# A change to a kernel

A Trainium2 kernel in raw Bass. Each change is traced through the code before it is run; then its result is given, and at the end why.

## The inputs

From the reference program:

~~~python
D_MODEL = 1024
BATCH = 1
SEQ = 256
DEPTH = 4
GRID_W = 64
CTX_LEN = 256
N_MIXERS = 3
EPS = 1e-6
NEG_INF = -1e30
ROPE_BASE = 10000.0
ADA_STD = 0.02
A_HEADS = 16
A_KV_HEADS = 4
A_HEAD_DIM = 64
A_WINDOW = 128
A_BLOCK = 128
A_WIDTH = A_HEADS * A_HEAD_DIM
A_KV_WIDTH = A_KV_HEADS * A_HEAD_DIM
A_IN = 2 * A_WIDTH + 2 * A_KV_WIDTH
B_HEADS = 8
B_NOPE = 128
B_ROPE = 64
B_VDIM = 128
B_Q_RANK = 256
B_KV_RANK = 128
B_BLOCK = 128
B_WIDTH = B_HEADS * B_VDIM
B_IN = B_Q_RANK + B_KV_RANK + B_ROPE + B_WIDTH
C_HEADS = 4
C_QK_DIM = 128
C_V_DIM = 256
C_QK_WIDTH = C_HEADS * C_QK_DIM
C_WIDTH = C_HEADS * C_V_DIM
C_CONV = 5
C_CHUNK = 128
C_IN = 2 * C_QK_WIDTH + 3 * C_WIDTH + 4 * C_HEADS
F_BIAS = 3.0
DEPTH_2 = 1
ATTN_HEADS = 8
ATTN_HD = 64
ATTN_WIDTH = ATTN_HEADS * ATTN_HD
DILATED_PATTERNS = ((128, 1), (512, 4), (2048, 16))
ATTN_BLOCK = 128
DN_HEADS = 4
DN_KD = 128
DN_VD = 128
DN_QK_WIDTH = DN_HEADS * DN_KD
DN_V_WIDTH = DN_HEADS * DN_VD
CONV_K = 4
DN_CHUNK = 64
def setup_inputs(seed=0):
    out = dict(first_inputs(seed))
    for name, value in second_inputs(seed + 1).items():
        if name != "x":
            out[name + "_2"] = value
    return out
def setup_inputs(seed=0):
    import zlib
    import numpy as np
    out = dict(_drawn_inputs(seed))
    spreads = {}
    factors = {'l0_sink': 8.0,
     'l1_g_qa': 3.266,
     'l3_sink': 8.0,
     'norm1_w_2': 4.444,
     'dt_bias_2': 4.01,
     'dn_norm_w_2': 7.798,
     'b_router_2': 64.0,
     'b1_2': 64.0,
     'b2_2': 64.0,
     'norm2_w_2': 8.0}
    for name, (base, spread) in spreads.items():
        noise = np.random.default_rng([zlib.crc32(name.encode()), seed]).standard_normal(out[name].shape)
        drawn = base * np.exp(spread * noise) if base else spread * noise
        out[name] = jnp.asarray(drawn.astype(out[name].dtype))
    for name, factor in factors.items():
        out[name] = (out[name] * factor).astype(out[name].dtype)
    return out
~~~

## The kernel

This version passes the check below. Parts that the changes do not touch are left out, as marked.

~~~python
from contextlib import ExitStack
import concourse.bass as bass
from concourse import mybir
F32 = mybir.dt.float32
I32 = mybir.dt.int32
U32 = mybir.dt.uint32
ALU = mybir.AluOpType
ACT = mybir.ActivationFunctionType
AX = mybir.AxisListType.X
P = 128
D = 1024
KT = D // P
LAT = 256
CTX = 256
TOK = LAT + CTX
TT = TOK // P
CH = 512
SLOTS = 3
# ... lines 19 to 22 left out
        self.sem, self.base = sem, 0
    def at(self, n):
        return self.base + n
    def passed(self, n):
        self.base += n
class Chain:
    def __init__(self, sem):
        self.sem, self.n = sem, 0
# ... lines 31 to 36 left out
class WeightStream:
    def __init__(self, slots, landed, used):
        self.slots, self.landed, self.used = slots, landed, used
        self.chunks, self.first, self.issued = [], {}, 0
    def add(self, name, w, cuts=None):
        self.first[name] = len(self.chunks)
# ... lines 43 to 47 left out
    def view(self, n):
        src, kt = self.chunks[n]
# ... lines 50 to 60 left out
def constant_tables():
# ... lines 62 to 67 left out
    pick = [(h, s) for h in range(2) for s in range(2)] + [(h, 2) for h in range(2)]
# ... lines 69 to 101 left out
    at, n = {}, 0
    for k, v in tabs.items():
        at[k] = (n, n + v.shape[1])
# ... lines 105 to 115 left out
def layers_and_experts_kernel(nc, t, consts_at, out):
    ctx = ExitStack()
    with ctx:
        def sb(name, shape, dt=F32):
            return ctx.enter_context(nc.sbuf_tensor(name, shape, dt))
        def sem(name):
            return Signal(ctx.enter_context(nc.semaphore(name)))
        XT = sb("XT", [P, KT, TOK])
        HT = sb("HT", [P, KT, TOK])
        RING_N = SLOTS * KT * CH
        ARENA_N = 22656
        BIG = sb("BIG", [P, RING_N + ARENA_N])
# ... lines 128 to 137 left out
        SM = sb("SM", [P, 720])
# ... lines 139 to 143 left out
            def take(self, *shape):
                n = 1
                for s in shape:
                    n *= s
                v = BIG[:, RING_N + self.at:RING_N + self.at + n]
                self.at += n
                assert self.at <= ARENA_N, self.at
                names = "abcd"[:len(shape)]
                return v.rearrange(f"p ({' '.join(names)}) -> p {' '.join(names)}",
                                   **dict(zip(names, shape))) if len(shape) > 1 else v
        YT = BIG[:, RING_N:RING_N + KT * TOK].rearrange("p (k t) -> p k t", k=KT)
        SQ = BIG[:, RING_N + KT * TOK:RING_N + 2 * KT * TOK].rearrange("p (k t) -> p k t", k=KT)
        PS = ctx.enter_context(nc.psum_tensor("PS", [P, 8, 512], F32))
# ... lines 157 to 159 left out
        ident, ones = const("ident"), const("ones")
# ... lines 161 to 212 left out
        S = {n: sem(n) for n in names}
        def at(name, n):
            return S[name].sem, S[name].at(n)
        def tile_signals(ends):
            said, n = [], 0
            for chunk in ends:
                n += chunk is None
                said.append(at("tile_ready", n) if chunk is None else (chunk_used.sem, chunk + 1))
# ... lines 221 to 252 left out
            def take(self, dve, j):
                l, c, _ = self.job[j]
                dve.wait_ge(*at("columns_ready", j + 1))
                bias = col("b_ada_2" if l == 4 else f"l{l}_b_ada")[:, 4 * c:4 * c + 4]
                nc.vector.tensor_tensor(modulation(l)[:, 4 * c:4 * c + 4, :].rearrange("p (h q) s -> p h q s", h=2), self.turned(j),
                                        bias.rearrange("p (h q) -> p h q", h=2).unsqueeze(3).to_broadcast([P, 2, 2, 1 if l == 4 else 2]),
                                        ALU.add).then_inc(
                    S["columns_taken"].sem, 1)
            def passed(self):
                for n in ("rows_copied", "columns_ready", "columns_taken"):
                    S[n].passed(len(self.job))
# ... lines 264 to 266 left out
        def square(act, k, tok, sq):
            nc.scalar.activation(sq[:, k, tok], XT[:, k, tok], ACT.Square).then_inc(S["squares_ready"].sem, 1)
# ... lines 269 to 273 left out
        def root(act, sums, tok, nth=0):
            act.wait_ge(*at("square_sum_ready", nth + 1))
            nc.scalar.activation(RMS[:, tok], sums, ACT.Sqrt, bias=const("eps"), scale=1.0 / D).then_inc(S["rms_ready"].sem, 1)
# ... lines 277 to 279 left out
        def residual(dve, tok):
            for k in range(KT):
                dve_chain.link(dve, nc.vector.tensor_tensor(YT[:, k, tok], YT[:, k, tok], RSTD[:, tok], ALU.mult))
                nc.vector.tensor_tensor(XT[:, k, tok], YT[:, k, tok], XT[:, k, tok], ALU.add).then_inc(S["residual_ready"].sem, 1)
        def norm_vector(dve, l, g_pre, streams, pending=False, part=0):
# ... lines 285 to 287 left out
            for tok in (LATENT, CONTEXT)[:streams]:
# ... lines 289 to 292 left out
                for k in range(KT):
                    nc.vector.tensor_tensor(HT[:, k, tok], XT[:, k, tok], RSTD[:, tok], ALU.mult).then_inc(S["normed_ready"].sem, 1)
# ... lines 295 to 307 left out
        def first_tiles(pe, pending, tiles, product):
            if pending:
                nc.tensor.matmul(PS[:, 6, 0:LAT], ones, SQ[:, 0, CONTEXT], start=True, stop=True).then_inc(
# ... lines 311 to 330 left out
        tok0, _, vec_rows = arena.take(TT, D), arena.take(KT * TOK), arena.take(3, P)
        early = consts_at["eps"][1]
        mods = Modulations(modulation_chunks(0, 0, 4), arena.take(256), 7)
        with nc.Block() as block:
            @block.sync
            def _(sp):
                sp.dma_start(vec_rows, t["vector_rows"].rearrange("r p n -> p r n")).then_inc(S["vectors_loaded"].sem, 16)
                sp.dma_start(CONST[:, 0:early], t["consts"][:, 0:early]).then_inc(S["consts_loaded"].sem, 16)
                sp.dma_start(tok0[:, 0:2, :], t["x"].rearrange("o (a p) d -> p (o a) d", p=P)).then_inc(S["tokens_loaded"].sem, 16)
                sp.dma_start(tok0[:, 2:4, :], t["ctx"].rearrange("o (a p) d -> p (o a) d", p=P)).then_inc(S["tokens_loaded"].sem, 16)
                ws.load_until(sp, 1)
                sp.dma_start(BC[:], t["broadcast_row"].partition_broadcast(P)).then_inc(S["late_loaded"].sem, 16)
                sp.dma_start(CONST[:, early:], t["consts"][:, early:]).then_inc(S["late_loaded"].sem, 16)
                ws.load_until(sp, mods.end)
            @block.gpsimd
            def _(pool):
                nc.gpsimd.memset(COND[:], 0.0).then_inc(S["a_ready"].sem, 1)
            @block.tensor
            def _(pe):
# ... lines 350 to 365 left out
                pe.wait_ge(*at("late_loaded", 32))
# ... lines 367 to 381 left out
            def _(dve):
                for k in range(KT):
                    dve.wait_ge(*at("transposed", k + 1))
                    nc.vector.tensor_copy(XT[:, k, :], PS[:, k % 6, :]).then_inc(S["transposed_taken"].sem, 1)
                inverse(dve, ALL)
                dve.wait_ge(*at("cond_ready", 1))
                for j in range(len(mods.job)):
                    mods.take(dve, j)
# ... lines 390 to 399 left out
        def project_out(l, ot, streams):
            first = ws.first[f"l{l}_w_out"]
# ... lines 402 to 404 left out
            with nc.Block() as block:
                @block.sync
                def _(sp):
                    ws.load_until(sp, first + 2)
                @block.tensor
                def _(pe):
                    def sum_tiles():
                        pe.wait_ge(*at("c_ready", 1))
                        nc.tensor.matmul(PS[:, 4, 0:LAT], ones, SQ[:, 0, LATENT], start=True, stop=True).then_inc(
                            S["square_sum_ready"].sem, 1)
                    for j, (s, m) in enumerate(tiles):
                        if s == 0 and m % 4 == 0:
                            ws.wait(pe, first + m // 4)
# ... lines 418 to 491 left out
        def attention(units, scale, score, value, mask_of, sink, gate, together=True, mods=None):
# ... lines 493 to 507 left out
            with nc.Block() as block:
                @block.sync
                def _(sp):
                    ws.load_until(sp, mods.end if mods else ws.done)
# ... lines 512 to 590 left out
                def _(dve):
# ... lines 592 to 622 left out
                    def gates(i):
                        dve.wait_ge(*at("heads_ready", i + 1))
                        o, z, src = gate(units[i], heads_at(i))
                        if z is None:
                            nc.vector.tensor_copy(o, src).then_inc(S["heads_taken"].sem, 1)
                        else:
                            nc.vector.tensor_tensor(o, src, z, ALU.mult).then_inc(S["heads_taken"].sem, 1)
# ... lines 630 to 649 left out
        def window_layer(i, need_ctx):
            w_in = f"l{i}_w_in"
            first = ws.first[w_in]
# ... lines 653 to 663 left out
            last = [j + 1 == len(tiles) or tiles[j + 1][2] != x[2] for j, x in enumerate(tiles)]
            done, n_plain = tile_signals([first + x[2] if e else None for x, e in zip(tiles, last)])
            roped = [j for j, x in enumerate(tiles) if x[0] in "qk"]
            with nc.Block() as block:
                @block.sync
                def _(sp):
                    ws.load_until(sp, first + 5)
                @block.tensor
                def _(pe):
# ... lines 673 to 681 left out
                    ws.wait(pe, first)
                    first_tiles(pe, pending, [(j, qtok // LAT, done[j]) for j in range(4)], latent_or_context)
                    for j, (kind, m, c, x, tok) in enumerate(tiles):
                        if j >= 4:
                            if tiles[j - 1][2] != c:
                                ws.wait(pe, first + c)
# ... lines 688 to 701 left out
                def _(act):
                    norm_scalar(act, i, 2, pending)
                    for j, (kind, m, c, x, tok) in enumerate(tiles):
                        act.wait_ge(*done[j])
                        dst = {"q": qt, "k": kt_, "v": v, "z": zt}[kind][:, m, 0:tok]
                        nc.scalar.activation(dst, PS[:, j % 4, 0:tok], ACT.Silu if kind == "z" else ACT.Copy).then_inc(
                            S["tile_taken"].sem, 1)
                @block.vector
                def _(dve):
                    norm_vector(dve, i, f"l{i}_g_pre", 2, pending)
                    for n, j in enumerate(roped):
                        kind, m, _, _, _ = tiles[j]
                        dve.wait_ge(*at("tile_taken", j + 1))
                        rope_turn(dve, (qt if kind == "q" else kt_)[:, m, :], n, tmp)
                    for h in range(4):
                        src = kt_[64 * (h % 2):64 * (h % 2) + 64, h // 2, :]
                        dve_chain.add(nc.vector.tensor_copy(keys[0:64, h, :], src))
                        dve_chain.add(nc.vector.tensor_copy(keys[64:128, h, :], src))
# ... lines 720 to 725 left out
            def score(h, u, k, out):
                half = slice(64 * h, 64 * h + 64)
# ... lines 728 to 741 left out
        def latent_layer():
# ... lines 743 to 754 left out
            last = [j + 1 == len(tiles) or tiles[j + 1][2] != x[2] for j, x in enumerate(tiles)]
            done, n_plain = tile_signals([x[2] if e else None for x, e in zip(tiles, last)])
            roped = [j for j, x in enumerate(tiles) if x[0] in ("kpe", "qr")]
            with nc.Block() as block:
                @block.sync
                def _(sp):
                    ws.load_until(sp, c_ukv + 1)
# ... lines 762 to 820 left out
                def _(act):
                    norm_scalar(act, 1, 2, True)
                    for j, (kind, m, c) in enumerate(tiles):
                        act.wait_ge(*done[j])
                        o = PS[:, j % 4, :]
                        dst = {"low": lowrank[:, m % 3, :], "kpe": kpe, "z": zt[:, m, :], "qr": qr[:, m % 4, :], "qn": qn[:, m, :],
# ... lines 827 to 833 left out
                        nc.scalar.activation(dst, o, ACT.Silu if kind == "z" else ACT.Copy).then_inc(S["tile_taken"].sem, 1)
# ... lines 835 to 858 left out
            def score(h, u, k, out):
                head, q, half = 2 * u[0] + h, slice(u[1] * P, (u[1] + 1) * P), slice(64 * h, 64 * h + 64)
# ... lines 861 to 881 left out
        def memory_layer():
            H, DV = 4, 256
# ... lines 884 to 898 left out
            def take(*shape):
                n = 1
                for x in shape:
                    n *= x
                v = SM[:, small[0]:small[0] + n]
                small[0] += n
                names = "abcd"[:len(shape)]
                return v if len(shape) == 1 else v.rearrange(f"p ({' '.join(names)}) -> p {' '.join(names)}",
                                                             **dict(zip(names, shape)))
# ... lines 908 to 918 left out
            last = [j + 1 == len(tiles) or tiles[j + 1][2] != x[2] for j, x in enumerate(tiles)]
            done, n_plain = tile_signals([c_in + x[2] if e else None for x, e in zip(tiles, last)])
            with nc.Block() as block:
                @block.sync
                def _(sp):
                    ws.load_until(sp, c_in + 7)
                @block.gpsimd
                def _(pool):
                    pool.wait_ge(*at("h_ready", 2 * KT))
                    nc.gpsimd.memset(raw[:, :, :, 0:2], 0.0)
                    nc.gpsimd.memset(raw[:, :, :, LAT + 2:LAT + 4], 0.0).then_inc(S["a_ready"].sem, 1)
                    nc.gpsimd.memset(va[:, :, :, DV:DV + 1], 1.0)
# ... lines 931 to 963 left out
                def _(act):
                    norm_scalar(act, 2, 2, True)
                    for j, (kind, m, c) in enumerate(tiles):
# ... lines 967 to 970 left out
                        if kind == "qk":
                            dst, o = raw[:, m, :, 2:LAT + 2], o.rearrange("p (s t) -> p s t", s=2)
                        elif kind == "v":
                            dst, o = va[:, m[1], 2 * m[0]:2 * m[0] + 2, 0:DV], o.rearrange("p (h v) -> p h v", h=2)
                        else:
                            dst = og[:, m[1], m[0] * CH:(m[0] + 1) * CH]
                        nc.scalar.activation(dst, o, ACT.Sigmoid if kind == "o" else ACT.Copy).then_inc(S["tile_taken"].sem, 1)
# ... lines 978 to 1023 left out
            with nc.Block() as block:
                @block.sync
                def _(sp):
                    ws.load_until(sp, z_in)
                @block.tensor
                def _(pe):
# ... lines 1030 to 1034 left out
                    nc.tensor.matmul(PS[:, 0, 16:32], const("from"), f[:, 16:32], start=True, stop=True)
                    nc.tensor.matmul(PS[:, 0, 32:64], ones, f, start=True, stop=True).then_inc(S["c_ready"].sem, 1)
# ... lines 1037 to 1131 left out
            with nc.Block() as block:
                @block.sync
                def _(sp):
                    ws.load_until(sp, z_in)
# ... lines 1136 to 1218 left out
                def _(dve):
# ... lines 1220 to 1228 left out
                    def combine(i):
# ... lines 1230 to 1233 left out
                        src = PS[:, 7, 0:DV]
                        fresh = first_at[(n, h)] == i
                        if j > 0:
                            x = inter[:, i % 2, 0:DV]
                            dve_chain.link(dve, nc.vector.tensor_tensor(x, src, x, ALU.add))
                            src = x
                        if fresh:
                            nc.vector.tensor_scalar(w, src, r, None, ALU.mult).then_inc(S["heads_taken"].sem, 1)
                        else:
                            nc.vector.scalar_tensor_tensor(w, src, r, w, ALU.mult, ALU.add).then_inc(S["heads_taken"].sem, 1)
# ... lines 1244 to 1288 left out
                def _(sp):
                    ws.load_until(sp, ws.done)
# ... lines 1291 to 1328 left out
                def _(pe):
                    for k in range(KT):
                        pe.wait_ge(*at("b_ready", TT * (k // 2 + 1)))
                        if k >= 4:
                            pe.wait_ge(*at("transposed_taken", k - 3))
                        for n in range(TT):
                            ins = nc.tensor.transpose(PS[:, k % 4, n * P:(n + 1) * P], hs[:, n, k // 2, k % 2 * P:k % 2 * P + P], ident)
                        ins.then_inc(S["transposed"].sem, 1)
            for n, k in (("a_ready", TT), ("b_ready", 16), ("squares_ready", 16 - len(shared)), ("inverse_ready", 1), ("rstd_ready", 1),
                         ("scaled_ready", KT), ("transposed", KT), ("transposed_taken", KT)):
                S[n].passed(k)
            project_out(2, ot, 2)
        memory_layer()
# ... lines 1342 to 1354 stand in the diff
        def hybrid_mixer():
            H = 4
            a = Arena()
            aq, ak, av = a.take(4, LAT), a.take(4, LAT), a.take(2, CH)
# ... lines 1359 to 1361 left out
            mixed = HT[:, :, 0:LAT]
            c_in = ws.first["w_in_2"]
            taps = col("conv_w_2").rearrange("p (j k) -> p j k", j=4)
            small = [0]
            def take(*shape):
                n = 1
                for x in shape:
                    n *= x
                v = SM[:, small[0]:small[0] + n]
                small[0] += n
                names = "abcd"[:len(shape)]
                return v if len(shape) == 1 else v.rearrange(f"p ({' '.join(names)}) -> p {' '.join(names)}",
                                                             **dict(zip(names, shape)))
# ... lines 1375 to 1394 left out
            last = [j + 1 == len(tiles) or tiles[j + 1][2] != x[2] for j, x in enumerate(tiles)]
            done, n_plain = tile_signals([c_in + x[2] if e else None for x, e in zip(tiles, last)])
            with nc.Block() as block:
                @block.sync
                def _(sp):
                    ws.load_until(sp, c_in + 6)
                @block.gpsimd
                def _(pool):
                    nc.gpsimd.memset(raw[:, :, 0:3], 0.0).then_inc(S["a_ready"].sem, 1)
                @block.tensor
                def _(pe):
                    for j, (kind, m, c) in enumerate(tiles):
# ... lines 1407 to 1424 left out
                        if 4 <= j < 12:
# ... lines 1426 to 1429 left out
                            nc.tensor.matmul(PS[:, 4 + k % 2, 0:LAT], ones, sq8[:, k, :], start=True, stop=True).then_inc(
# ... lines 1431 to 1441 left out
                def _(act):
                    norm_scalar(act, 4, 1)
                    act.wait_ge(*at("a_ready", 1))
                    for j, (kind, m, c) in enumerate(tiles):
                        act.wait_ge(*done[j])
                        o = PS[:, j % 4, :]
                        dst, o = {"aq": (aq[:, m % 4, :], o[:, 0:LAT]), "ak": (ak[:, m % 4, :], o[:, 0:LAT]),
                                  "qkv": (raw[:, m, 3:LAT + 3], o[:, 0:LAT]), "ba": (ba, o[:, 0:16].rearrange("p (a n) -> p a n", a=2))}[kind]
                        nc.scalar.copy(dst, o).then_inc(S["tile_taken"].sem, 1)
# ... lines 1451 to 1511 left out
            with nc.Block() as block:
                @block.sync
                def _(sp):
                    ws.load_until(sp, c_in + 7)
                @block.tensor
                def _(pe):
# ... lines 1518 to 1523 left out
                    nc.tensor.matmul(PS[:, 0, 8:16], ones, flat(g), start=True, stop=True).then_inc(S["a_ready"].sem, 1)
# ... lines 1525 to 1610 left out
                def _(sp):
                    ws.load_until(sp, c_in + 8)
                @block.gpsimd
                def _(pool):
                    for l, bsize in enumerate(levels):
                        if l >= 1:
                            pool.wait_ge(*at("b_ready", 2 * l))
                        nc.gpsimd.tensor_tensor(lo, amat_t, const(f"low{bsize}T").unsqueeze(1).to_broadcast([P, 8, P]),
                                                ALU.mult).then_inc(S["a_ready"].sem, 1)
# ... lines 1620 to 1672 left out
                def _(dve):
                    for l in range(L):
                        for n in range(2):
                            if l < L - 1:
                                dve.wait_ge(*at("d_ready", 2 * l + n + 1))
                                v = x[:, 4 * n:4 * n + 4, :]
                                nc.vector.tensor_tensor(v, v, bank4(2 + n), ALU.subtract).then_inc(S["e_ready"].sem, 1)
                            dve.wait_ge(*at("g_ready", 2 * l + n + 1))
                            v = x_t[:, 4 * n:4 * n + 4, :]
                            nc.vector.tensor_tensor(v, v, bank4(4 + n), ALU.subtract).then_inc(S["f_ready"].sem, 1)
# ... lines 1683 to 1749 left out
            def score(h, u, k, out):
                half = slice(64 * h, 64 * h + 64)
# ... lines 1752 to 1760 left out
            first = ws.first["w_out_2"]
            done, n_plain = tile_signals([None, None, None, first, None, None, None, first + 1])
            with nc.Block() as block:
                @block.sync
                def _(sp):
                    ws.load_until(sp, first + 2)
                    for c in early_chunks:
                        load_expert_chunk(sp, 0, c)
                @block.tensor
                def _(pe):
                    for m in range(KT):
                        if m % 4 == 0:
                            ws.wait(pe, first + m // 4)
                        w = ws.view(first + m // 4)
                        for k in range(KT):
                            ins = nc.tensor.matmul(PS[:, m, 0:LAT], w[:, k, m % 4 * P:m % 4 * P + P], mixed[:, k, :], start=(k == 0),
                                                   stop=(k == KT - 1))
                        ins.then_inc(done[m][0], 1)
                    sum_squares(pe, LATENT, PS[:, 0, 0:LAT], hybrid_squares)
                @block.scalar
                def _(act):
                    for k in range(KT):
                        act.wait_ge(*at("residual_ready", k + 1))
                        square(act, k, LATENT, hybrid_squares)
                    root(act, PS[:, 0, 0:LAT], LATENT)
                @block.vector
                def _(dve):
                    for m in range(KT):
                        dve.wait_ge(*done[m])
                        nc.vector.scalar_tensor_tensor(XT[:, m, 0:LAT], PS[:, m, 0:LAT], modulation(4)[:, 2 * KT + m, :],
                                                       XT[:, m, 0:LAT], ALU.mult, ALU.add).then_inc(S["residual_ready"].sem, 1)
                    inverse(dve, LATENT)
# ... lines 1793 to 1798 left out
        def routed_experts():
            E, K, SLOT, F = 32, 4, 64, 1024
            MAX_BLOCKS = LAT * K // SLOT + E
            W = expert_weights
            bias_landed = ctx.enter_context(nc.semaphore("expert_bias_landed"))
            rest = [12 * 2048]
            def take(buf, at, *shape):
                n = 1
                for x in shape:
                    n *= x
                v = buf[:, at[0]:at[0] + n]
                at[0] += n
                names = "abcd"[:len(shape)]
# ... lines 1812 to 1818 stand in the diff
            onehot, placed = take(BIG, rest, 2, K, E), take(BIG, rest, 2, K, E)
# ... lines 1820 to 1835 stand in the diff
            gsum, count, blocks, pend, pos = take(SM, sm, 2), take(SM, sm, E), take(SM, sm, E), take(SM, sm, E), take(SM, sm, 2, E)
            dest, dest0, slot, tmp = take(SM, sm, 2, K), take(SM, sm, 2, K), take(SM, sm, 1), take(SM, sm, E)
            some, rank, scratch = take(SM, sm, E), take(SM, sm, E), take(SM, sm, E)
            plan_by = take(SM, sm, 5)
            plan = take(SM, sm, P).bitcast(I32)
            i8 = take(SM, sm, 2, 8).bitcast(U32)
            def flat(x):
                return x.rearrange("p a b -> p (a b)")
            with nc.Block() as block:
# ... lines 1845 to 1856 stand in the diff
                    act.wait_ge(*at("scores_ready", 1))
                    nc.scalar.copy(scores_by[0:E, :], PS[0:E, 4, 0:LAT]).then_inc(S["e_ready"].sem, 1)
                    for n in range(4):
                        act.wait_ge(*at("transposed", n + 1))
                        nc.scalar.copy(htok[:, n // 2, n % 2 * 512:n % 2 * 512 + 512], PS[:, n, :]).then_inc(S["d_ready"].sem, 1)
                    act.wait_ge(*at("transposed", 5))
                    nc.scalar.copy(gain_split, PS[:, 4, :])
                    for g in range(2):
                        nc.scalar.copy(gain_rows[:, g * 512:g * 512 + 512], PS[:, 6 + g, :])
                @block.tensor
                def _(pe):
                    pe.wait_ge(*at("tokens_loaded", 16))
                    for k in range(KT):
                        pe.wait_ge(*at("h_ready", k + 1))
                        ins = nc.tensor.matmul(PS[0:E, 4, 0:LAT], w_router[:, k, :], HT[:, k, 0:LAT], start=(k == 0), stop=(k == KT - 1))
# ... lines 1872 to 1876 left out
                    for n in range(4):
                        for j in range(4):
                            ins = nc.tensor.transpose(PS[:, n, j * P:(j + 1) * P], HT[:, n % 2 * 4 + j, n // 2 * P:(n // 2 + 1) * P], ident)
                        ins.then_inc(S["transposed"].sem, 1)
                    for k in range(KT):
                        column = modulation(4)[:, 5 * KT + k, :]
                        at_g = slice(k % 4 * P, k % 4 * P + P)
# ... lines 1884 to 1887 left out
                    nc.tensor.matmul(PS[:, 5, 0:E], ones, sel[:, 0, :], start=True, stop=False)
                    nc.tensor.matmul(PS[:, 5, 0:E], ones, sel[:, 1, :], start=False, stop=True)
                    nc.tensor.matmul(PS[:, 5, E:2 * E], const("before"), sel[:, 0, :], start=True, stop=True)
                    nc.tensor.matmul(PS[:, 5, 2 * E:3 * E], const("before"), sel[:, 1, :], start=True, stop=False)
                    nc.tensor.matmul(PS[:, 5, 2 * E:3 * E], ones, sel[:, 0, :], start=False, stop=True).then_inc(S["b_ready"].sem, 1)
# ... lines 1893 to 1898 left out
                def _(dve):
# ... lines 1900 to 1909 left out
                    link(nc.vector.tensor_copy(idx, i8[:, :, 0:K]))
                    for n in range(2):
                        link(tt(onehot[:, n, :, :], const("expert_row").unsqueeze(1).to_broadcast([P, K, E]),
                                idx[:, n, :].unsqueeze(2).to_broadcast([P, K, E]), ALU.is_equal))
                    for n in range(2):
                        link(nc.vector.tensor_reduce(sel[:, n, :], onehot[:, n, :, :].rearrange("p k e -> p e k"), AX, ALU.add))
                    link(tt(gates, v8[:, :, 0:K], v8[:, :, 0:1].to_broadcast([P, 2, K]), ALU.subtract))
# ... lines 1917 to 1921 left out
                    for r in range(1, LAT // SLOT):
                        link(nc.vector.scalar_tensor_tensor(blocks, count, float(SLOT * r), blocks, ALU.is_gt, ALU.add))
                    link(nc.vector.tensor_tensor_scan(pend, ones[:, 0:E], blocks, 0.0, ALU.mult, ALU.add))
                    link(tt(tmp, pend, blocks, ALU.subtract))
                    link(nc.vector.scalar_tensor_tensor(pos, tmp.unsqueeze(1).to_broadcast([P, 2, E]), float(SLOT),
                                                        PS[:, 5, E:3 * E].rearrange("p (n e) -> p n e", n=2), ALU.mult, ALU.add))
                    for n in range(2):
                        link(tt(placed[:, n, :, :], onehot[:, n, :, :], pos[:, n, :].unsqueeze(1).to_broadcast([P, K, E]), ALU.mult))
                        link(nc.vector.tensor_reduce(dest[:, n, :], placed[:, n, :, :], AX, ALU.add))
            norm_passed(1)
            for n, k in (("transposed", 5), ("d_ready", 4), ("scores_ready", 1), ("a_ready", 1), ("b_ready", 1), ("c_ready", 1), ("e_ready", 1),
                         ("tokens_loaded", 16)):
                S[n].passed(k)
            used = ctx.enter_context(nc.semaphore("expert_chunk_used"))
# ... lines 1936 to 1942 stand in the diff
                    return eng.value_load(plan[3:4, 0:1], min_val=LAT * K // SLOT, max_val=MAX_BLOCKS)
                @block.sync
                def _(sp):
                    sp.wait_ge(loop["plan_copied"], 1)
                    loads = sp.value_load(plan[4:5, 0:1], min_val=1, max_val=E)
# ... lines 1948 to 1958 stand in the diff
                        for a in range(2):
                            for g in range(2):
                                ins = nc.tensor.matmul(PS[64 * g:64 * g + 64, 6, :], pick[:, a, :], htok[:, a, g * 512:g * 512 + 512],
                                                       start=(a == 0), stop=(a == 1))
                        ins.then_inc(loop["gathered"], 1)
                    def turn_gathered(i):
# ... lines 1965 to 1967 left out
                        ins.then_inc(loop["gather_turned"], 1)
                    def scatter():
                        for a in range(2):
                            for g in range(2):
# ... lines 1972 to 1987 stand in the diff
                                                           W[:, c, half * F + g * 512:half * F + g * 512 + 512], start=False, stop=(c == 7))
                            ins.then_inc(used, 1)
                    def gather_next(i):
                        pe.wait_ge(loop["pick_ready"], i + 2)
# ... lines 1992 to 1996 left out
                    def second_products(i, load):
# ... lines 1998 to 2003 left out
                        for k in range(KT):
                            if k % 2 == 0:
                                pe.wait_ge(chunk_landed[8 + k // 2], load * 16 + 16)
                            for g in range(2):
                                ins = nc.tensor.matmul(PS[64 * g:64 * g + 64, 7, :], at_[:, k % 4, k // 4, :],
                                                       W[:, 8 + k // 2, k % 2 * D + g * 512:k % 2 * D + g * 512 + 512], start=(k == 0),
                                                       stop=(k == KT - 1))
                            if k % 2 == 1:
                                ins.then_inc(used, 1)
                    pe.wait_ge(loop["pick_ready"], 1)
                    gather()
# ... lines 2015 to 2021 stand in the diff
                        ins = nc.tensor.transpose(PS[0:E, 7, n * P:(n + 1) * P], gates_of[:, n, :], ident)
                    ins.then_inc(loop["gates_turned"], 1)
                    gather_next(0)
                    pe.wait_ge(loop["gates_copied"], 1)
                    second_products(0, 0)
                    pe.wait_ge(loop["xt_copied"], 2)
                    for r, src in enumerate((dest0, gates)):
                        for n in range(2):
                            if r + n == 2:
                                pe.wait_ge(loop["y_copied"], 1)
                            for k in range(K):
                                ins = nc.tensor.matmul(PS[:, 4 + 2 * r + n, k * P:(k + 1) * P], src[:, n, k:k + 1].to_broadcast([P, P]), ident,
                                                       start=True, stop=True)
                            ins.then_inc(loop["places_ready"], 1)
                    pe.wait_ge(loop["places_copied"], 4)
                    load = pe.value_load(plan[0:1, 1:2], min_val=0, max_val=E - 1)
                    first_products(1, load)
# ... lines 2039 to 2046 stand in the diff
                    n = trips(pe)
                    with pe.Fori(2, n) as i:
                        load = pe.value_load(plan[0:1, bass.ds(i, 1)], min_val=0, max_val=E - 1)
                        first_products(i, load)
                        gather_next(i)
                        scatter_last(i)
                        second_products(i, load)
                    scatter_last(n)
                @block.scalar
                def _(act):
# ... lines 2057 to 2060 left out
                    def copy_turned(i):
                        act.wait_ge(loop["gather_turned"], i + 1)
                        nc.scalar.copy(xt, PS[:, 6, :].rearrange("p (j g s) -> p j g s", j=4, g=2)).then_inc(loop["xt_copied"], 1)
# ... lines 2064 to 2072 left out
                    act.wait_ge(loop["gates_turned"], 1)
                    nc.scalar.copy(gates_by[0:E, :], PS[0:E, 7, 0:LAT]).then_inc(loop["gates_copied"], 1)
                    n = trips(act)
                    with act.Fori(0, n) as i:
                        one_block(i)
                @block.vector
                def _(dve):
                    steps = ctx.enter_context(nc.semaphore("block_steps"))
                    def tables(done):
                        for n in range(2):
                            nc.vector.tensor_tensor(eq[:, n, :, :], const("slot_row").unsqueeze(1).to_broadcast([P, K, SLOT]),
                                                    dest[:, n, :].unsqueeze(2).to_broadcast([P, K, SLOT]), ALU.is_equal).then_inc(steps, 1)
                        dve.wait_ge(steps, done(2))
                        nc.vector.tensor_scalar(dest, dest, -float(SLOT), None, ALU.add).then_inc(steps, 1)
                        nc.vector.tensor_reduce(pick[:, 0, :], eq[:, 0, :, :].rearrange("p k s -> p s k"), AX, ALU.add).then_inc(steps, 1)
                        nc.vector.tensor_reduce(pick[:, 1, :], eq[:, 1, :, :].rearrange("p k s -> p s k"), AX, ALU.add).then_inc(
# ... lines 2089 to 2104 left out
                    nc.vector.tensor_copy(plan[0:5, :], PS[0:5, 7, 0:P]).then_inc(loop["plan_copied"], 1)
# ... lines 2106 to 2108 left out
                    nc.vector.tensor_tensor(gates, gates, gsum.unsqueeze(2).to_broadcast([P, 2, K]), ALU.mult).then_inc(loop["gates_ready"], 1)
                    dve.wait_ge(loop["gates_ready"], 1)
                    for n in range(2):
                        link(nc.vector.tensor_tensor(placed[:, n, :, :], onehot[:, n, :, :],
                                                     gates[:, n, :].unsqueeze(2).to_broadcast([P, K, E]), ALU.mult))
# ... lines 2114 to 2118 left out
                    def activation(i):
                        dve.wait_ge(used, i * 12 + 8)
# ... lines 2121 to 2128 left out
                    def gates_of_slots(i):
                        nc.vector.scalar_tensor_tensor(eq2, drow, slot, grow, ALU.is_equal, ALU.mult).then_inc(steps, 1)
                        dve.wait_ge(steps, i * 8 + 11)
                        nc.vector.tensor_scalar(slot, slot, float(SLOT), None, ALU.add).then_inc(steps, 1)
                    def spread_slots():
                        nc.vector.tensor_reduce(spread, eq2.rearrange("p k t -> p t k"), AX, ALU.add).then_inc(loop["spread_ready"], 1)
# ... lines 2135 to 2144 stand in the diff
                            nc.vector.tensor_copy(dst[:, :, n * P:(n + 1) * P],
                                                  PS[:, 4 + 2 * r + n, :].rearrange("p (k t) -> p k t", k=K)).then_inc(loop["places_copied"], 1)
                    dve.wait_ge(loop["places_copied"], 4)
                    gates_of_slots(0)
# ... lines 2149 to 2152 left out
                    with dve.Fori(1, n) as i:
                        activation(i)
                        gates_of_slots(i)
                        dve.wait_ge(loop["scattered"], i)
                        spread_slots()
# ... lines 2158 to 2164 stand in the diff
            with nc.Block() as block:
                @block.scalar
                def _(act):
                    for b in range(4):
                        nc.scalar.activation(squares[:, b, :], PS[:, b, :], ACT.Square, accum_out=square_sums[:, b:b + 1]).then_inc(last["half_summed"], 1)
                    for n in range(2):
                        act.wait_ge(last["tile_summed"], n + 1)
                        nc.scalar.activation(rms[:, n:n + 1], sums[:, n:n + 1], ACT.Sqrt, bias=const("eps"), scale=1.0 / D).then_inc(last["last_rms_ready"], 1)
                @block.vector
                def _(dve):
                    for n in range(2):
# ... lines 2176 to 2181 stand in the diff
                        for g in range(2):
                            nc.vector.scalar_tensor_tensor(out_rows[:, n, g * 512:g * 512 + 512], PS[:, 2 * n + g, :], rstd[:, n:n + 1],
                                                           norm_rows[:, g * 512:g * 512 + 512], ALU.mult, ALU.mult).then_inc(last["tile_normed"], 1)
                @block.sync
                def _(sp):
                    for n in range(2):
                        sp.wait_ge(last["tile_normed"], 2 * n + 2)
                        sp.dma_start(out[0, n * P:(n + 1) * P, :], out_rows[:, n, :]).then_inc(last["tile_stored"], 16)
                    sp.wait_ge(last["tile_stored"], 32)
# ... lines 2191 to 2213 left out
    table, at = constant_tables()
# ... lines 2215 to 2220 left out
~~~

## The check

Each version is built for the chip and then run in the instruction-level simulator with its race detector on. The run must end, and the outputs must be finite and agree with the reference within bounds. A version can fail by a data race, a semaphore race, a deadlock, NaN or inf, wrong values, a read of memory that it has not written, or a refusal by the build. The simulator fills memory that was never written with NaN and refuses most reads of bytes that still belong to an earlier tile. The race detector takes semaphore waits and drains, with what follows from them, as order. Queue order serves between TensorE's matmuls and transposes, except in the row-tile case below; on another engine it does not order a compute instruction's write after an earlier compute instruction's read, whatever the distance. It also counts as data races, when nothing orders them, two engines on one PSUM bank and 32-partition quadrant, reads included; two matmuls from different row tiles of one tiling mode into one bank and quadrant; and two Pool instructions in which different Q7 cores both read or both write the same 16 partitions, the cores being counted from each operand's start partition. A wait on an engine's compute instruction covers its earlier compute instructions. Most reads of SBUF or PSUM bytes last written under another tensor's name are refused, padding included.

## Change 1, to the kernel above

~~~diff
--- before.py
+++ after.py
@@ -1342,13 +1342,14 @@
         window_layer(3, False)
         expert_weights = BIG[:, 0:12 * 2048].rearrange("p (c n) -> p c n", c=12)
         chunk_landed = [ctx.enter_context(nc.semaphore(f"expert_chunk{c}_landed")) for c in range(12)]
-        def load_expert_chunk(sp, e, c):
+        def load_expert_chunk(sp, e, c, dst=None, signal=None):
             if c < 8:
-                src, dst = t["w1_2"].rearrange("e d f -> (e d) f")[bass.ds(e * D + c * P, P), :], expert_weights[:, c, :]
+                src = t["w1_2"].rearrange("e d f -> (e d) f")[bass.ds(e * D + c * P, P), :]
+                dst = expert_weights[:, c, :] if dst is None else dst
             else:
                 src = t["w2_2"].rearrange("e f d -> (e f) d")[bass.ds(e * D + (c - 8) * 2 * P, 2 * P), :].rearrange("(j p) n -> p j n", p=P)
                 dst = expert_weights[:, c, :].rearrange("p (j n) -> p j n", j=2)
-            sp.dma_start(dst, src).then_inc(chunk_landed[c], 16)
+            sp.dma_start(dst, src).then_inc(signal or chunk_landed[c], 16)
         free_slot = (ws.first["w_out_2"] + 2) % SLOTS
         early_chunks = [2 * free_slot, 2 * free_slot + 1, *range(6, 12)]
         hybrid_squares = PW[:, 2 * TOK:2 * TOK + KT * LAT].rearrange("p (k t) -> p k t", k=KT)
@@ -1812,7 +1813,7 @@
                 return v if len(shape) == 1 else v.rearrange(f"p ({' '.join(names)}) -> p {' '.join(names)}",
                                                              **dict(zip(names, shape)))
             htok = take(BIG, rest, 2, D)
-            bias1 = take(BIG, rest, 2 * F)
+            bias1 = take(BIG, rest, F)
             bias2 = take(BIG, rest, D)
             w_router = take(BIG, rest, KT, E)
             scores_by = take(BIG, rest, LAT)
@@ -1820,16 +1821,20 @@
             gates_of = take(BIG, rest, 2, E)
             gates_by = take(BIG, rest, LAT)
             gain_split = take(BIG, rest, 512)
-            gain_rows = take(BIG, rest, D)
             xg = take(BIG, rest, 512)
-            norm_rows = take(BIG, rest, D)
+            norm_rows = bias2
             pw = [0]
             gate_, up, sig, act_ = (take(PW, pw, 512) for _ in range(4))
             xt, at_, ys = take(PW, pw, 4, 2, SLOT), take(PW, pw, 4, 2, SLOT), take(PW, pw, 512)
             eq = take(PW, pw, 2, K, SLOT)
-            hbuf, hat = HT[:].rearrange("p k t -> p (k t)"), [0]
-            drow, grow, eq2 = (take(hbuf, hat, K, LAT) for _ in range(3))
-            pick, spread = take(hbuf, hat, 2, SLOT), take(hbuf, hat, LAT)
+            drow, grow, eq2 = (take(BIG, rest, K, LAT) for _ in range(3))
+            pick, spread = take(BIG, rest, 2, SLOT), take(BIG, rest, LAT)
+            assert rest[0] <= RING_N + ARENA_N
+            gain_rows = eq2.rearrange("p k t -> p (k t)")
+            STAGED = 4
+            staging = [x[:].rearrange("p k t -> p (k t)")[:, n * 2048:(n + 1) * 2048] for x in (XT, HT) for n in range(2)]
+            def load_bias1(sp, e):
+                sp.dma_start(bias1[0:64:32, :], t["b1_2"][e, :].rearrange("o (h f) -> (o h) f", h=2)).then_inc(bias_landed, 16)
             sm = [0]
             lg, sel = take(SM, sm, 2, E), take(SM, sm, 2, E)
             v8, gates, idx = take(SM, sm, 2, 8), take(SM, sm, 2, K), take(SM, sm, 2, K)
@@ -1845,12 +1850,11 @@
                 @block.sync
                 def _(sp):
                     sp.dma_start(w_router, t["w_router_2"].rearrange("(k p) e -> p k e", p=P)).then_inc(S["tokens_loaded"].sem, 16)
-                    sp.dma_start(bias1[0:1, :], t["b1_2"][0:1, :]).then_inc(bias_landed, 16)
+                    load_bias1(sp, slice(0, 1))
                     for c in range(12):
                         if c not in early_chunks:
                             load_expert_chunk(sp, 0, c)
                     sp.dma_start(bias2[0:E, :], t["b2_2"]).then_inc(S["late_loaded"].sem, 16)
-                    sp.dma_start(norm_rows, t["final_norm_w_2"].partition_broadcast(P)).then_inc(S["late_loaded"].sem, 16)
                 @block.scalar
                 def _(act):
                     norm_scalar(act, 4, 1, part=1)
@@ -1936,7 +1940,10 @@
             loop = {n: ctx.enter_context(nc.semaphore(n)) for n in (
                 "pick_ready spread_ready gathered gathered_copied gate_clipped sigmoid_ready act_ready act_turned "
                 "act_copied y_copied scattered bias_used plan_ready plan_turned plan_copied gate_exp_ready gates_ready gates_spread "
-                "places_ready places_copied gates_turned gates_copied bias2_scaled gather_turned xt_copied".split())}
+                "places_ready places_copied gates_turned gates_copied bias2_scaled bias2_used place_free gather_turned xt_copied".split())}
+            chunk_moved = [ctx.enter_context(nc.semaphore(f"expert_chunk{c}_moved")) for c in range(STAGED)]
+            chunk_staged = [ctx.enter_context(nc.semaphore(f"expert_chunk{c}_staged")) for c in range(STAGED)]
+            norm_landed = ctx.enter_context(nc.semaphore("final_norm_landed"))
             with nc.Block() as block:
                 def trips(eng):
                     eng.wait_ge(loop["plan_copied"], 1)
@@ -1948,11 +1955,29 @@
                     with sp.Fori(1, loads) as i:
                         e = sp.value_load(plan[1:2, bass.ds(i, 1)], min_val=0, max_val=E - 1)
                         last = sp.value_load(plan[2:3, bass.ds(i, 1)], min_val=0, max_val=MAX_BLOCKS)
+                        for c in range(STAGED):
+                            sp.wait_ge(chunk_moved[c], i)
+                            load_expert_chunk(sp, e, c, staging[c], chunk_staged[c])
                         sp.wait_ge(loop["bias_used"], last + 1)
-                        sp.dma_start(bias1[0:1, :], t["b1_2"][bass.ds(e, 1), :]).then_inc(bias_landed, 16)
-                        for c in range(12):
+                        load_bias1(sp, bass.ds(e, 1))
+                        for c in range(STAGED, 12):
                             sp.wait_ge(used, last * 12 + (c + 1))
                             load_expert_chunk(sp, e, c)
+                    sp.wait_ge(loop["bias2_used"], 1)
+                    sp.dma_start(norm_rows, t["final_norm_w_2"].partition_broadcast(P)).then_inc(norm_landed, 16)
+                @block.gpsimd
+                def _(pool):
+                    for c in range(STAGED):
+                        pool.sem_inc(chunk_moved[c], 1)
+                    pool.wait_ge(loop["plan_copied"], 1)
+                    loads = pool.value_load(plan[4:5, 0:1], min_val=1, max_val=E)
+                    with pool.Fori(1, loads) as i:
+                        last = pool.value_load(plan[2:3, bass.ds(i, 1)], min_val=0, max_val=MAX_BLOCKS)
+                        for c in range(STAGED):
+                            pool.wait_ge(chunk_staged[c], i * 16)
+                            pool.wait_ge(used, last * 12 + (c + 1))
+                            pool.sem_inc(loop["place_free"], 1)
+                            nc.gpsimd.tensor_copy(W[:, c, :], staging[c]).then_inc(chunk_moved[c], 1)
                 @block.tensor
                 def _(pe):
                     def gather():
@@ -1972,16 +1997,20 @@
                                 ins = nc.tensor.matmul(PS[:, 2 * a + g, :], spread[64 * g:64 * g + 64, a * P:(a + 1) * P],
                                                        ys[64 * g:64 * g + 64, :], start=False, stop=False, skip_group_check=True)
                         ins.then_inc(loop["scattered"], 1)
-                    def first_products(i, load):
+                    def first_products(i, load, first=False):
                         pe.wait_ge(bias_landed, load * 16 + 16)
-                        for half in range(2):
-                            for g in range(2):
-                                ins = nc.tensor.matmul(PS[64 * g:64 * g + 64, 4 + half, :], ones[0:1, 0:SLOT],
-                                                       bias1[0:1, half * F + g * 512:half * F + g * 512 + 512], start=True, stop=False)
+                        for g in range(2):
+                            for half in range(2):
+                                row = slice(32 * half, 32 * half + 1)
+                                ins = nc.tensor.matmul(PS[64 * g:64 * g + 64, 4 + half, :], ones[row, 0:SLOT],
+                                                       bias1[row, g * 512:g * 512 + 512], start=True, stop=False)
                         ins.then_inc(loop["bias_used"], 1)
                         pe.wait_ge(loop["xt_copied"], i + 1)
                         for c in range(8):
-                            pe.wait_ge(chunk_landed[c], load * 16 + 16)
+                            if c < STAGED and not first:
+                                pe.wait_ge(chunk_moved[c], load + 1)
+                            else:
+                                pe.wait_ge(chunk_landed[c], load * 16 + 16)
                             for half in range(2):
                                 for g in range(2):
                                     ins = nc.tensor.matmul(PS[64 * g:64 * g + 64, 4 + half, :], xt[:, c % 4, c // 4, :],
@@ -2015,7 +2044,7 @@
                     turn_gathered(0)
                     pe.wait_ge(loop["plan_ready"], 1)
                     nc.tensor.transpose(PS[0:5, 7, 0:P], plan_by, ident).then_inc(loop["plan_turned"], 1)
-                    first_products(0, 0)
+                    first_products(0, 0, first=True)
                     pe.wait_ge(loop["gates_spread"], 2)
                     pe.wait_ge(loop["plan_copied"], 1)
                     for n in range(2):
@@ -2039,8 +2068,9 @@
                     pe.wait_ge(loop["bias2_scaled"], 1)
                     for a in range(2):
                         for g in range(2):
-                            nc.tensor.matmul(PS[:, 2 * a + g, :], gates_by[0:E, a * P:(a + 1) * P], bias2[0:E, g * 512:g * 512 + 512],
-                                             start=False, stop=False, skip_group_check=True)
+                            ins = nc.tensor.matmul(PS[:, 2 * a + g, :], gates_by[0:E, a * P:(a + 1) * P], bias2[0:E, g * 512:g * 512 + 512],
+                                                   start=False, stop=False, skip_group_check=True)
+                    ins.then_inc(loop["bias2_used"], 1)
                     gather_next(1)
                     scatter_last(1)
                     second_products(1, load)
@@ -2135,10 +2165,11 @@
                     def outputs(i):
                         dve.wait_ge(used, i * 12 + 12)
                         nc.vector.tensor_tensor(ys, PS[:, 7, :], gain_split, ALU.mult).then_inc(loop["y_copied"], 1)
-                    dve.wait_ge(*at("late_loaded", 32))
+                    dve.wait_ge(*at("late_loaded", 16))
                     nc.vector.tensor_tensor(bias2[0:E, :], bias2[0:E, :], gain_rows[0:E, :], ALU.mult).then_inc(loop["bias2_scaled"], 1)
                     activation(0)
                     outputs(0)
+                    dve.wait_ge(loop["bias2_scaled"], 1)
                     for r, dst in enumerate((drow, grow)):
                         for n in range(2):
                             dve.wait_ge(loop["places_ready"], 2 * r + n + 1)
@@ -2158,7 +2189,7 @@
                         dve.wait_ge(loop["gathered"], i + 2)
                         tables(lambda x: i * 8 + (12 + x))
                         outputs(i)
-            S["late_loaded"].passed(32)
+            S["late_loaded"].passed(16)
             out_rows, squares = htok, take(PW, [0], 4, 512)
             square_sums, sums, rms, rstd = take(SM, sm, 4), take(SM, sm, 2), take(SM, sm, 2), take(SM, sm, 2)
             last = {n: ctx.enter_context(nc.semaphore(n)) for n in "half_summed tile_summed last_rms_ready tile_normed tile_stored".split()}
@@ -2176,6 +2207,7 @@
                         dve.wait_ge(last["half_summed"], 2 * n + 2)
                         nc.vector.tensor_tensor(sums[:, n:n + 1], square_sums[:, 2 * n:2 * n + 1], square_sums[:, 2 * n + 1:2 * n + 2],
                                                 ALU.add).then_inc(last["tile_summed"], 1)
+                    dve.wait_ge(norm_landed, 16)
                     for n in range(2):
                         dve.wait_ge(last["last_rms_ready"], n + 1)
                         dve_chain.link(dve, nc.vector.reciprocal(rstd[:, n:n + 1], rms[:, n:n + 1]))
~~~

### Trace

1. Hunks in order.
- `load_expert_chunk` gains `dst` and `signal`.
- `bias1` shrinks from 2F to F columns.
- `norm_rows` becomes `bias2`. `drow, grow, eq2, pick, spread` move from HT to BIG, and `gain_rows` aliases `eq2`.
- `staging` is four 2048-column views of XT and HT. `load_bias1` writes partitions 0 and 32.
- Block 1 loads bias through the helper and drops the norm DMA.
- New semaphores: `bias2_used`, `place_free`, `chunk_moved[4]`, `chunk_staged[4]`, `norm_landed`.
- SP stages chunks 0..3, loads 4..11 directly, and loads the norm row at the end.
- Pool copies staging into W.
- The bias matmuls use rows 0 and 32. Waits for chunks 0..3 move to `chunk_moved`.
- The bias2 matmuls signal. DVE waits on `late_loaded` 16, on `bias2_scaled` before the places, and on `norm_landed` in the last block.

2. Does BIG have room? `rest` starts at 24576.
- `htok` 2048 gives 26624, `bias1` 27648, `bias2` 28672, `w_router` 28928, `scores_by` 29184, `onehot, placed` 29696, `gates_of` 29760, `gates_by` 30016, `gain_split` 30528, `xg` 31040.
- Three tables of 1024 give 34112, `pick` 34240, `spread` 34496.
- The limit is 12288 + 22656 = 34944 elements. That leaves 448 elements, 1792 bytes per partition, so the new assert holds.

3. Bias layout. `"o (h f) -> (o h) f", h=2` gives rows [0:1024] and [1024:2048] of one expert. Old column `half * F + g * 512` becomes row `32*half`, column `g * 512`, which is the same value. A DMA takes partitions from dim 0, and here dim 0 steps 32 partitions with count 2. The single-row-step rule concerns compute engines, so the destination is not excluded by it. Each matmul has both operands starting on the same partition, 0 or 32, with K = 1; both starts are legal row tiles.

4. Do the two row tiles meet in one PSUM bank? Half 0 is row tile 0 into bank 4 and half 1 is row tile 32 into bank 5, for both values of g. The Trainium skill's PSUM page forbids different row tiles in one bank and quadrant. Here the order is bank 4, 5, 4, 5, and each bank sees one row tile. The following `xt` products use K = 128, another tiling mode. The bias2 products (K = 32) and scatter (K = 64) go to banks 0..3. No pair collides. `start=True` covers the same columns and quadrants as before, and `bias_used` sits on the last of the four matmuls, whose completion covers the earlier ones.

5. Staging over XT and HT: is either still live? SP reaches the first staging DMA after `sp.wait_ge(loop["plan_copied"], 1)` in the second block. HT's printed reads in `routed_experts`, the router product and the transposes, are in the first block, and its former tables have moved. XT's printed use ends with the residual into `XT[:, m, 0:LAT]`. The transposes that seed banks 0..3 fall in left-out lines, but `scatter` and the final squares do not read XT. No printed line in the loop block reads XT.

6. The handshake by numbers, chunk c < 4.
- Start: Pool's `sem_inc` makes `chunk_moved` 1.
- i = 1: SP waits >= 1 and stages, raising `chunk_staged` to 16. Pool waits 16 and `used >= last*12+c+1`, copies, and `chunk_moved` becomes 2. PE with load = 1 waits `load + 1` = 2.
- i = 2: SP waits 2, so copy 1 has finished reading staging. Staged becomes 32, moved 3.
- i = 31 with 32 loads: SP waits 31, staged reaches 496, moved 32, and PE waits 32.

7. Can block 1 with load 0 pass wrongly? It waits moved >= 1, met by the initial increment. PE has already passed `chunk_landed[c]` >= 16 in `first_products(0, 0, first=True)`. The copy for i = 1 cannot overwrite early: `last` names expert 0's last block, and `used` advances 8 + 4 = 12 per block, chunk c's increment being number c + 1.

8. Can different increments meet one `chunk_moved` wait? A copy's increment needs staged data, which needs SP to have seen the initial value. Each later copy needs SP to have seen the previous one. The increments form a chain. `place_free` has no printed waiter. The Pool copies all start at partition 0, so cores keep to their own partitions. Their writes to W follow the original DMA through PE's landed wait and `used`.

9. Is there a cycle? SP trip i first waits for Pool trip i-1, which needs staging from trip i-1 and `used` of expert i-2's last block. PE reaches that block on loads issued by trip i-2. Then SP waits for `bias_used` and `used` of expert i-1, whose chunks 4..11 and bias were issued in trip i-1, while its chunks 0..3 depend only on Pool trip i-1. PE never needs trip i for expert i-1. The order advances.

10. `gain_rows` over `eq2`. ScalarE writes it in the first block and DVE reads it in the `bias2` multiply. The first write of `eq2` is `gates_of_slots(0)`, after `dve.wait_ge(loop["bias2_scaled"], 1)`. VectorE queue order alone would not serve, and that wait supplies the order. `drow` and `grow` are filled by the places copies before `gates_of_slots` reads them. `pick` is written by `tables` before its signal.

11. `norm_rows` over `bias2`. The multiply is followed by PE's `bias2_scaled` wait, the four matmuls, and `bias2_used` on the last. SP waits for that before the broadcast DMA. DVE reads `norm_rows` after `dve.wait_ge(norm_landed, 16)`. `late_loaded` now has one DMA in this phase, matching the 16 in both the wait and `passed`.

12. Pool's operands are SBUF to SBUF, [128, 2048] fp32, legal for GpSimd; `plan` is read after `plan_copied`. Eleven semaphores are added; the total cannot be formed from the printed lines.

13. No fault was found. The riskiest access is Pool's overwrite of W[:, c, :] for the next expert, closed by `pool.wait_ge(used, last * 12 + (c + 1))` together with PE's `chunk_moved` wait. Residual doubt lies in the strided two-partition DMA and unseen XT readers. The forecast is a pass.

Verdict before the run: it passes the check (chance of passing: 80 in 100).

### Result

The version passed the check. It also gave the right result on a Trainium2 chip.

## Why change 1 passed

A near version failed with a semaphore race:

~~~text
SemaphoreRace: SP (I-11664) increments semaphore 151:expert_chunk2_landed from 16 to 32 and is not ordered after PE (I-11858)'s wait for it >= 16, which can be met by SP (I-11398) (incremented it to 16) and also by this update: on hardware the wait may pass after either.
~~~

From that version to this one:

~~~diff
--- before.py
+++ after.py
@@ -1343,5 +1343,5 @@
         expert_weights = BIG[:, 0:12 * 2048].rearrange("p (c n) -> p c n", c=12)
         chunk_landed = [ctx.enter_context(nc.semaphore(f"expert_chunk{c}_landed")) for c in range(12)]
-        def load_expert_chunk(sp, e, c, dst=None):
+        def load_expert_chunk(sp, e, c, dst=None, signal=None):
             if c < 8:
                 src = t["w1_2"].rearrange("e d f -> (e d) f")[bass.ds(e * D + c * P, P), :]
@@ -1350,5 +1350,5 @@
                 src = t["w2_2"].rearrange("e f d -> (e f) d")[bass.ds(e * D + (c - 8) * 2 * P, 2 * P), :].rearrange("(j p) n -> p j n", p=P)
                 dst = expert_weights[:, c, :].rearrange("p (j n) -> p j n", j=2)
-            sp.dma_start(dst, src).then_inc(chunk_landed[c], 16)
+            sp.dma_start(dst, src).then_inc(signal or chunk_landed[c], 16)
         free_slot = (ws.first["w_out_2"] + 2) % SLOTS
         early_chunks = [2 * free_slot, 2 * free_slot + 1, *range(6, 12)]
@@ -1943,4 +1943,5 @@
                 "places_ready places_copied gates_turned gates_copied bias2_scaled bias2_used place_free gather_turned xt_copied".split())}
             chunk_moved = [ctx.enter_context(nc.semaphore(f"expert_chunk{c}_moved")) for c in range(STAGED)]
+            chunk_staged = [ctx.enter_context(nc.semaphore(f"expert_chunk{c}_staged")) for c in range(STAGED)]
             norm_landed = ctx.enter_context(nc.semaphore("final_norm_landed"))
             with nc.Block() as block:
@@ -1957,5 +1958,5 @@
                         for c in range(STAGED):
                             sp.wait_ge(chunk_moved[c], i)
-                            load_expert_chunk(sp, e, c, staging[c])
+                            load_expert_chunk(sp, e, c, staging[c], chunk_staged[c])
                         sp.wait_ge(loop["bias_used"], last + 1)
                         load_bias1(sp, bass.ds(e, 1))
@@ -1974,5 +1975,5 @@
                         last = pool.value_load(plan[2:3, bass.ds(i, 1)], min_val=0, max_val=MAX_BLOCKS)
                         for c in range(STAGED):
-                            pool.wait_ge(chunk_landed[c], i * 16 + 16)
+                            pool.wait_ge(chunk_staged[c], i * 16)
                             pool.wait_ge(used, last * 12 + (c + 1))
                             pool.sem_inc(loop["place_free"], 1)
~~~

The weak spot is the completion signal of the staged loads. SP may issue one once `sp.wait_ge(chunk_moved[c], i)` passes, and for i = 1 Pool's initial `sem_inc` already meets it. SP's earlier wait on `plan_copied` needs only PE's `plan_by` transpose, which stands before `first_products(0, 0, first=True)`. For chunk 2, nothing therefore puts the staged load after PE's `chunk_landed[c]` >= 16 wait, or after the landing of the first load, which that wait counts.

In the near version that load raised `chunk_landed[c]`. The message names the pair for chunk 2: SP's update from 16 to 32 and PE's wait >= 16. The rule behind the message: an update that can also meet a wait must be ordered after it or after the increments that the wait counted. The Trainium skill's DMA page gives the chip's reason: two DMAs in flight on one semaphore can fill the count before the first has landed. The near version's result on a chip is not run.

Here `then_inc(signal or chunk_landed[c], 16)` with `chunk_staged[c]` separates them. For c < 4, `chunk_landed[c]` gets only its first 16. Pool waits `i * 16`, and the next staged load waits for the `chunk_moved[c]` of the copy behind that wait. For chunks 4 to 11, `sp.wait_ge(used, last * 12 + (c + 1))` puts each reload after PE's use.

The trace in hindsight. Steps 6 and 7 carried the forecast: they count the handshake (16 and 2, then 32 and 3, up to 496 and 32) and keep the copy behind `used`. One sentence of step 5 is false: XT's printed use does not end with the residual write, since `square(act, k, LATENT, hybrid_squares)` reads `XT[:, k, tok]` after `residual_ready`. That read stands in a block before the expert loop, so the step's conclusion is not changed by it. The gap is in step 8, which asks about `chunk_moved` only; the near version broke on `chunk_landed`, and no step asks why staged loads need their own semaphore or whether two can meet one `chunk_staged` wait. Step 5 rested on left-out lines for readers of XT. The check's pass settles that doubt and the strided two-partition bias DMA for the simulator; the correct chip run supports both there. The semaphore total that step 12 could not form was accepted by the build.

To carry over. When a change issues a DMA earlier, ahead of the consumer's wait on the previous load, check every semaphore that DMA increments: if a wait still open can be met by it, and it is ordered after neither that wait nor the increments that the wait counts, order it so or give the early DMA a separate semaphore, whose next increment is ordered after its own waiter or after the increments that the waiter counts.
